# A change to a kernel

A Trainium2 kernel in Tile. Each change is traced through the code before it is run; then its result is given, and at the end why.

## The inputs

From the reference program:

~~~python
D_MODEL = 1024
BATCH = 1
SEQ = 256
DEPTH = 2
RWKV_HEADS = 8
RWKV_HEAD_DIM = 64
RWKV_WIDTH = RWKV_HEADS * RWKV_HEAD_DIM
DECAY_LORA = 64
ICLR_LORA = 64
GATE_LORA = 128
RWKV_GN_EPS = 64e-5
RWKV_COLS = 3 * RWKV_WIDTH + DECAY_LORA + ICLR_LORA + GATE_LORA
RWKV_SPLITS = (RWKV_WIDTH, 2 * RWKV_WIDTH, 3 * RWKV_WIDTH, 3 * RWKV_WIDTH + DECAY_LORA, 3 * RWKV_WIDTH + DECAY_LORA + ICLR_LORA)
NSA_Q_HEADS = 8
NSA_KV_HEADS = 2
NSA_GROUP = NSA_Q_HEADS // NSA_KV_HEADS
NSA_HEAD_DIM = 64
NSA_WIDTH = NSA_Q_HEADS * NSA_HEAD_DIM
CMP_STRIDE = 16
CMP_BLOCK = 2 * CMP_STRIDE
CMP_HIDDEN = 256
SEL_BLOCK = 64
SEL_TOPK = 16
WINDOW = 512
Q_BLOCK = 128
FORCE_SCORE = 1e4
NEG_INF = -1e30
ROPE_THETA = 500000.0
ROPE_DIM = NSA_HEAD_DIM // 4
KV_COLS = 6 * NSA_KV_HEADS * NSA_HEAD_DIM
NSA_GATE_COLS = 3 * NSA_Q_HEADS
MERGE_COLS = 2 * D_MODEL
IN_COLS = RWKV_COLS + NSA_WIDTH + KV_COLS + NSA_GATE_COLS + MERGE_COLS
N_EXPERTS = 16
N_GROUPS = 4
TOP_K = 2
D_EXPERT = 512
~~~

The reference program's inputs, by name, type and shape:

~~~text
x: float32 [1, 256, 1024]
c: float32 [1, 1024]
w_ada: float32 [2, 1024, 6144]
b_ada: float32 [2, 6144]
norm_g: float32 [2, 2, 1024]
w_in: float32 [2, 1024, 5144]
b_in: float32 [2, 5144]
rwkv_mu: float32 [2, 1792]
rwkv_w0: float32 [2, 512]
rwkv_w2: float32 [2, 64, 512]
rwkv_a0: float32 [2, 512]
rwkv_a2: float32 [2, 64, 512]
rwkv_g2: float32 [2, 128, 512]
rwkv_k_k: float32 [2, 512]
rwkv_k_a: float32 [2, 512]
rwkv_r_k: float32 [2, 8, 64]
rwkv_gn_g: float32 [2, 512]
rwkv_gn_b: float32 [2, 512]
qk_norm_g: float32 [2, 4, 64]
cmp_pos: float32 [2, 2, 32, 64]
cmp_w1: float32 [2, 2, 2048, 256]
cmp_w2: float32 [2, 2, 256, 64]
w_up_rwkv: float32 [2, 512, 1024]
w_up_nsa: float32 [2, 512, 1024]
w_out: float32 [2, 1024, 1024]
router_w: float32 [1024, 16]
router_b: float32 [16]
exp_w_gate: float32 [2, 16, 1024, 512]
exp_w_up: float32 [2, 16, 1024, 512]
exp_w_down: float32 [2, 16, 512, 1024]
~~~

## The kernel

This version passes the check below. Parts that the changes do not touch are left out, as marked.

~~~python
import itertools
import math
from contextlib import ExitStack, contextmanager
import numpy as np
import concourse.bass as bass
import concourse.tile as tile
from concourse import mybir
from concourse._compat import with_exitstack
F32 = mybir.dt.float32
F32R = mybir.dt.float32r
I32 = mybir.dt.int32
AF = mybir.ActivationFunctionType
ALU = mybir.AluOpType
AX = mybir.AxisListType
T = 256
D = 1024
L = 2
NK = D // 128
NE = 16
NPAIR = NE // 2
ORDER = (0, 1, 6, 7, 2, 3, 4, 5)
CAP = 64
LATER = 0
PW = (2,)
STEPS = "a p0 p1 a i0 a i1 k c0 a b p2 a i2 c1 h a p3 a i3 c2 a c3 a q z m4 r"
MS, MP, MQ = 0, 0, 0
XB = 4
RA_N, RB_N, RC_N = 3, 5, 6
NEG = -1e30
TINY = float(np.finfo(np.float32).tiny)
DEC = 0.5 * math.exp(-0.5)
GELU_C = math.sqrt(2.0 / math.pi)
MAGIC = float(0x5F3759DF)
V_ADA, V_NG, V_BIN, V_MU, V_W0, V_A0, V_KK, V_KA, V_RK, V_GNG, V_GNB, V_BM, V_C = (
    0, 48, 64, 78, 92, 96, 100, 104, 108, 112, 116, 120, 136)
NV = 144
C_ID, C_B64, C_TRI, C_SM, C_AM, C_CM, C_B8, C_LM = 0, 128, 256, 384, 640, 896, 1024, 1152
C_BM, C_DJ, C_IO, C_RM, C_LOW, C_COS, C_SIN, C_CC, C_CS, C_RI = (
    1536, 1552, 1560, 1816, 2072, 2088, 2104, 2120, 2128, 2136)
C_ST = 2138
NCST = 2170
R_B, R_G = 0, 1304
NR = 1304 + 256
M_WA, M_G2, M_C2, M_CP, M_WG = 0, 512, 1024, 1280, 1312
NM = 1312 + 192
def _rope(pos):
    inv = np.power(np.float32(500000.0), -np.arange(8, dtype=np.float32) * np.float32(2.0) / np.float32(16))
    ang = pos.astype(np.float32)[:, None] * inv[None, :].astype(np.float32)
    return np.cos(ang).astype(np.float32), np.sin(ang).astype(np.float32)
def _constants():
# ... lines 51 to 81 left out
    c[:32, C_CC:C_CC + 8] = np.tile(co, (2, 1))
    c[:32, C_CS:C_CS + 8] = np.tile(si, (2, 1))
# ... lines 84 to 88 left out
def tile_trunk(ctx: ExitStack, tc: tile.TileContext, a: dict, layers=L, dump=None):
    nc = tc.nc
    ve, ac, po, pe, sp = nc.vector, nc.scalar, nc.gpsimd, nc.tensor, nc.sync
    dump = dump or (lambda *x: None)
    cst = ctx.enter_context(tc.tile_pool(name="cst", bufs=1))
    ringa = ctx.enter_context(tc.tile_pool(name="ringa", bufs=RA_N, reuse_waits="tile"))
    ringd = ctx.enter_context(tc.tile_pool(name="ringd", bufs=1, reuse_waits="tile"))
    lay = ctx.enter_context(tc.tile_pool(name="lay", bufs=1))
    tn = ctx.enter_context(tc.tile_pool(name="tn", bufs=2))
    phase = {}
    def psum_phase(name, **bufs):
        if phase:
            phase["stack"].close()
        phase["stack"] = ExitStack()
        phase["pool"] = phase["stack"].enter_context(
            tc.tile_pool(name="ps" + name, bufs=2, space=bass.MemoryType.PSUM, reuse_waits="tile"))
        phase["bufs"] = bufs
    def ps(tag):
        return phase["pool"].tile([128, 512], F32, name="ps_" + tag, tag=tag, bufs=phase["bufs"][tag])
    C = cst.tile([128, NCST], F32, name="C")
    ac.dma_start(C[:, 0:128], a["cst"][:, 0:128])
    ident = C[:, C_ID:C_ID + 128]
    ones = cst.tile([128, 128], F32, name="ones")
    ve.memset(ones, 1.0)
    mhalf = cst.tile([128, 1], F32, name="mhalf")
    ve.memset(mhalf, -0.5)
    xT = cst.tile([128, NK, T], F32, name="xT")
    crow = cst.tile([128, D], F32, name="crow")
    rw = cst.tile([128, NK * NE + NE], F32, name="rw")
    @contextmanager
    def later(n):
        tc.cur_priority += n
        yield
        tc.cur_priority -= n
    def load(name, *idx, pool=None):
        w = (pool or ringa).tile([128, 2048], F32, name="w", tag="w")
        src = a[name]
        for i in idx:
            src = src[i]
        sp.dma_start(w, src)
        return w
    def rsqrt_n(x, n, pool, parts=128):
        it = pool.tile([128, n], I32, name="rs_i", tag=f"rs_i{n}")[:parts]
        h = pool.tile([128, n], F32, name="rs_h", tag=f"rs_h{n}")[:parts]
        t = pool.tile([128, n], F32, name="rs_t", tag=f"rs_t{n}")[:parts]
# ... lines 134 to 137 left out
        for i in range(3):
            ve.tensor_mul(t, y, y)
            ve.tensor_mul(t, t, h)
            y2 = pool.tile([128, n], F32, name="rs_y", tag=f"rs_y{n}_{i % 2}")[:parts]
            ve.scalar_tensor_tensor(y2, t, 1.5, y, op0=ALU.add, op1=ALU.mult)
            y = y2
        return y
    def rsqrt(x, n, pool, parts=128):
        if n not in PW:
            return rsqrt_n(x, n, pool, parts)
        y = pool.tile([128, n], F32, name="rs", tag=f"rs{n}")[:parts]
        po.tensor_tensor(y, x, mhalf[:parts].to_broadcast([parts, n]), op=ALU.pow)
        return y
    def bc(ap, shape):
        return ap.to_broadcast(shape)
    def load_vec(l):
        v = lay.tile([128, NV], F32, name="vec", tag="vec", bufs=2)
        ac.dma_start(v, a["vec"][l])
        return v
    def ada_begin(v):
        cs = lay.tile([128, NK], F32, name="cs", tag="cs")
        ac.activation(cs, v[:, V_C:V_C + 8], AF.Tanh, scale=0.5)
        ve.tensor_scalar(cs, cs, 0.5, 0.5, op0=ALU.mult, op1=ALU.add)
        ve.tensor_mul(cs, cs, v[:, V_C:V_C + 8])
        return cs
    def ada_piece(l, ci, mod, v):
        for r in range(2):
            w = load("ada", l, ci, r, pool=ringd).rearrange("p (j k) -> p j k", j=2)
            for j in range(2):
                o = 4 * ci + 2 * r + j
                ve.tensor_tensor_reduce(w[:, j, :], w[:, j, :], crow, 1.0, 0.0, op0=ALU.mult, op1=ALU.add,
                                        accum_out=mod[:, o:o + 1])
        ve.tensor_add(mod[:, ci * 4:ci * 4 + 4], mod[:, ci * 4:ci * 4 + 4], v[:, V_ADA + ci * 4:V_ADA + ci * 4 + 4])
    def sumsq(p, d, sq):
        ac.activation(sq, xT[:, d, :], AF.Square)
        for tt in range(2):
            pe.matmul(p[:, tt * 128:tt * 128 + 128], lhsT=sq[:, tt * 128:tt * 128 + 128], rhs=ones,
                      start=(d == 0 and tt == 0), stop=(d == NK - 1), skip_group_check=True)
    def norm_rs(p):
        ms = tn.tile([128, 2], F32, name="ms", tag="ms")
        ve.tensor_scalar(ms, p[:, 0:256:128], 1.0 / D, 1e-6, op0=ALU.mult, op1=ALU.add)
        return rsqrt(ms, 2, tn)
    def norm_gain(v, which, mod, sc0):
        G = tn.tile([128, NK], F32, name="ng", tag="ng")
        ve.scalar_tensor_tensor(G, mod[:, sc0:sc0 + 8], 1.0, v[:, V_NG + 8 * which:V_NG + 8 * which + 8],
                                op0=ALU.add, op1=ALU.mult)
        return G
    def rs_rows(rs):
        rx = tn.tile([128, 2, 128], F32, name="rx", tag="rx", bufs=1)
        ve.tensor_copy(rx, bc(rs.unsqueeze(2), [128, 2, 128]))
        pr = ps("tr")
        for tt in range(2):
            pe.transpose(pr[:, tt * 128:tt * 128 + 128], rx[:, tt, :], ident)
        r = lay.tile([128, T], F32, name="rsb", tag="rsb")
        ac.activation(r, pr[:, 0:T], AF.Copy)
        return r
    def norm_apply(hT, pr, G, mod, sh0):
        for k in range(NK):
            h = hT[:, k, 0:T]
            ve.scalar_tensor_tensor(h, xT[:, k, :], G[:, k:k + 1], pr[:, 0:T], op0=ALU.mult, op1=ALU.mult)
            ac.activation(h, h, AF.Identity, bias=mod[:, sh0 + k:sh0 + k + 1])
    def split(hi, lo, x):
        ac.activation(hi, x, AF.Copy)
        ve.tensor_sub(lo, x, hi.bitcast(F32))
    def split_w(pool, w):
        wh, wl = [pool.tile([128, NK, 128], F32R, name=f"w2{i}", tag=f"w2{i}") for i in range(2)]
        split(wh, wl, w)
        return wh, wl
    def mm3(out, w2, x2, ks=range(NK)):
        for k in ks:
            for i, j in ((0, 0), (1, 0), (0, 1)):
                pe.matmul(out, lhsT=w2[i][:, k, :], rhs=x2[j][:, k, :], start=(k == ks[0] and not (i or j)),
                          stop=(k == ks[-1] and j == 1), skip_group_check=True)
    persist = {}
    psum_phase("A0", mm=2, tr=2, rw=2, sq=1, rc=1)
    v = load_vec(0)
    sp.dma_start(xT, a["x"])
    cs = ada_begin(v)
    pss = ps("sq")
    for k in range(NK):
        sq = tn.tile([128, T], F32, name="nt1", tag="nt1")
        sumsq(pss, k, sq)
    persist["pr"] = rs_rows(norm_rs(pss))
    mod = lay.tile([128, 48], F32, name="mod", tag="mod", bufs=2)
    with tc.tile_pool(name="start", bufs=8, reuse_waits="tile") as start:
        csx = start.tile([128, NK, 32], F32, name="csx", tag="csx", bufs=1)
        ve.tensor_copy(csx, bc(cs.unsqueeze(2), [128, NK, 32]))
        part = start.tile([128, 1], F32, name="part", tag="part", bufs=1)
        ve.memset(part, 1.0 / 32)
        for ci in range(4):
            p = ps("mm")
            for r in range(2):
                w = load("ada0", ci, r, pool=start)
                for j in range(4):
                    pe.matmul(p[32 * j:32 * j + 32, :], lhsT=csx[:, 4 * r + j], rhs=w[:, 512 * j:512 * j + 512],
                              start=(r == 0), stop=(r == 1), skip_group_check=True)
            rows_ = start.tile([128, 512], F32, name="adar", tag="adar", bufs=2)
# ... lines 235 to 241 left out
    with tc.tile_pool(name="silu", bufs=1) as silu:
        t = silu.tile([128, D], F32, name="t")
# ... lines 244 to 247 left out
    for l in range(layers):
        mod, v = persist["mod"], persist["vec"]
        todo = [(l, ci, mod, v) for ci in range(4, 12)]
        if l + 1 < layers:
            mod2, v2 = lay.tile([128, 48], F32, name="mod", tag="mod", bufs=2), load_vec(l + 1)
            persist["mod"], persist["vec"] = mod2, v2
            todo += [(l + 1, ci, mod2, v2) for ci in range(4)]
        hT = lay.tile([128, NK, T + 1], F32, name="hT", tag="hT")
        norm_apply(hT, persist["pr"], norm_gain(v, 0, mod, 8), mod, 0)
        dump(f"h{l}", hT[:, :, 0:T])
        P = ExitStack()
        wk = P.enter_context(tc.tile_pool(name=f"wk{l}", bufs=1, reuse_waits="tile"))
        row = wk.tile([128, NR], F32, name="row")
        mis = wk.tile([128, NM], F32, name="mis")
# ... lines 262 to 266 left out
        hv = wk.tile([128, 8], F32, name="hv")
        ve.tensor_scalar(hv, v[:, V_W0:V_W0 + 8], 0.5, None, op0=ALU.mult)
        hka = wk.tile([128, 8], F32, name="hka")
        ve.tensor_scalar(hka[:, 0:4], v[:, V_KA:V_KA + 4], 0.5, None, op0=ALU.mult)
        ve.tensor_scalar(hka[:, 4:8], v[:, V_KA:V_KA + 4], -0.5, 1.0, op0=ALU.mult, op1=ALU.add)
        omu = wk.tile([128, 28], F32, name="omu")
        ve.tensor_scalar(omu[:, 0:14], v[:, V_MU:V_MU + 14], -1.0, 1.0, op0=ALU.mult, op1=ALU.add)
        ve.tensor_mul(omu[:, 14:28], omu[:, 0:14], v[:, V_BIN:V_BIN + 14])
        hbm = wk.tile([128, 16], F32, name="hbm")
        ve.tensor_scalar(hbm, v[:, V_BM:V_BM + 16], 0.5, None, op0=ALU.mult)
        yaT = wk.tile([128, 4, T], F32, name="yaT")
        ybT = wk.tile([128, 4, T], F32, name="ybT")
        win = persist.pop("win", {})
        def wcol(ci, l=l, win=win):
            if ci not in win:
                win[ci] = load("win", l, ci).rearrange("p (k n) -> p k n", k=NK)
            return win[ci]
        NA = ExitStack()
        nka = NA.enter_context(tc.tile_pool(name=f"nka{l}", bufs=1, reuse_waits="tile", side="right"))
        RP = ExitStack()
        rk3 = RP.enter_context(tc.tile_pool(name=f"ri{l}", bufs=1, reuse_waits="tile", side="right"))
        rk2 = RP.enter_context(tc.tile_pool(name=f"rk{l}", bufs=1, reuse_waits="tile", side="right"))
        RQ = ExitStack()
        rk1 = RQ.enter_context(tc.tile_pool(name=f"rp{l}", bufs=1, reuse_waits="tile"))
        def rt(shape, name, bufs=1, dt=F32):
            return (rk3 if name in ("Xs", "TT", "Tm", "Al") else rk2).tile([128] + shape, dt, name=name, tag=name, bufs=bufs)
        def rp(shape, name, bufs=1, dt=F32):
            return rk1.tile([128] + shape, dt, name=name, tag=name, bufs=bufs)
        def proj(col, j, out):
            ci, o = col
            w = wcol(ci)
            p = ps("mm")
            for k in range(NK):
                pe.matmul(p[:, 0:T], lhsT=w[:, k, o:o + 128], rhs=hT[:, k, 0:T], start=(k == 0), stop=(k == NK - 1))
            pb = rp([T + 1], "pb", 2)
            po.memset(pb[:, 0:1], 0.0)
            ac.activation(pb[:, 1:T + 1], p[:, 0:T], AF.Identity, bias=v[:, V_BIN + j:V_BIN + j + 1])
            t = rp([T], "pbt")
            ac.activation(t, p[:, 0:T], AF.Identity, scale=omu[:, j:j + 1], bias=omu[:, 14 + j:15 + j])
            ve.scalar_tensor_tensor(out, pb[:, 0:T], v[:, V_MU + j:V_MU + j + 1], t, op0=ALU.mult, op1=ALU.add)
# ... lines 307 to 309 left out
        TL = rp([2, T], "TL")
# ... lines 311 to 329 left out
        def prep(p):
# ... lines 331 to 348 left out
            GP = rt([4, 65], "GP", 2)
# ... lines 350 to 361 left out
            ve.tensor_scalar(s4, pss[:, 0:256:64], 1e-24, None, op0=ALU.max)
            rn = rsqrt(s4, 4, tn)
            rx = rp([T], "sq").rearrange("p (a d) -> p a d", a=4)
            ve.tensor_copy(rx, bc(rn.unsqueeze(2), [128, 4, 64]))
# ... lines 366 to 375 left out
            BK = rp([4, 128], "BK", 1)
# ... lines 377 to 379 left out
            AR, AT, RB = ARs[p % 2], ATs[p % 2], RBs[p % 2]
# ... lines 381 to 393 left out
            SC = rt([4, 256], "SC", 2)
# ... lines 395 to 407 left out
            UV = rt([4, 128], "UV", 2)
# ... lines 409 to 417 left out
        def inverse(p, AR, AT, RB, SC, UV, bkt, GP, gT, bon):
# ... lines 419 to 428 left out
            AB = rt([8, 4, 8], "AB", 1)
            ac.activation(AB.rearrange("p s c t -> p (s c t)"), pab[:, 0:256], AF.Copy)
            X = rt([4, 8], "X", 2)
# ... lines 432 to 436 left out
            TT = rt([4, 128], "TT", 2)
# ... lines 438 to 444 left out
            for li in range(3):
# ... lines 446 to 456 left out
                if li < 2:
                    Tm, TTn = rt([4, 128], "Tm", 2), rt([4, 128], "TT", 2)
                    ve.tensor_sub(TTn, TT, p24)
                    TT = TTn
# ... lines 461 to 463 left out
                    ac.activation(Tm.rearrange("p c n -> p (c n)"), p1, AF.Copy)
                else:
                    for h in range(2):
                        s = slice(64 * h, 64 * h + 64)
                        ve.tensor_sub(TTd[s], TT[s, :, s], p24[s, :, s])
            return TTd
        def chain(p, TTd, AR, AT, RB, SC, UV, bkt, GP, gT, bon):
            S = None
            pRY, pUS = ps("sq"), ps("rc")
            pR, pY = pRY[:, 0:256], pRY[:, 256:512]
            for c in range(4):
# ... lines 475 to 486 left out
                if c < 3:
# ... lines 488 to 492 left out
                    if c:
                        ve.tensor_add(Sn, S, pS[:, 0:64])
                        ve.tensor_scalar(Sn, Sn, GP[:, c, 64:65], None, op0=ALU.mult)
                    else:
                        ve.tensor_scalar(Sn, pS[:, 0:64], GP[:, c, 64:65], None, op0=ALU.mult)
                for h in range(2):
# ... lines 499 to 504 left out
                if c < 3:
                    S = Sn
# ... lines 507 to 516 left out
            ve.tensor_scalar(var, var, 1.0 / 64, 64e-5, op0=ALU.mult, op1=ALU.add)
            rstd = rsqrt(var, 4, tn)
            po.tensor_mul(yc, yc, rstd.unsqueeze(2).to_broadcast([128, 4, 64]))
            pyt = pUS[:, 256:512]
# ... lines 521 to 530 left out
        def ada_step():
            if todo:
                ada_piece(*todo.pop(0))
        merged = iter(range(16))
        def merges(n, h2=None):
            for j in itertools.islice(merged, n):
                w = wcol(12 + j // 2)
                p = ps("sq" if h2 and j % 3 == 2 else "mm")
                o = 128 * (j % 2)
                if h2:
                    mm3(p[:, 0:T], split_w(wsp, w[:, :, o:o + 128]), h2)
                else:
                    for k in range(NK):
                        pe.matmul(p[:, 0:T], lhsT=w[:, k, o:o + 128], rhs=hT[:, k, 0:T], start=(k == 0), stop=(k == NK - 1))
                ac.activation(mth[:, j, :], p[:, 0:T], AF.Tanh, scale=0.5, bias=hbm[:, j:j + 1])
        def nt(shape, name, bufs=1, dt=F32, pool=None):
            return (pool or nka).tile([128] + shape, dt, name=name, tag=name, bufs=bufs)
        QK = nt([2, 12, 64], "QK")
        KC = nt([2, 256], "KC")
        VS = nt([2, 2, 128], "VS")
        GT = nt([2, 24], "GT")
        def tok(tt, w, n, p, po_):
            for k in range(NK):
                pe.matmul(p[:, po_:po_ + n], lhsT=hT[:, k, tt * 128:tt * 128 + 128], rhs=w[:, k, 0:n],
                          start=(k == 0), stop=(k == NK - 1), skip_group_check=True)
        def rows2(o, n):
            return row[:, o:o + n].unsqueeze(1).to_broadcast([128, 2, n])
# ... lines 558 to 560 left out
        KCZ = nt([2, 32], "KCZ")
        VC = nt([4, 64], "VC")
        gv = row[:, R_G:R_G + 256].rearrange("p (i d) -> p i d", i=4)
        def rms_rope(x, parts, n, gains, cosv, sinv, name):
# ... lines 565 to 568 left out
            ve.tensor_scalar(ss, ss, 1.0 / 64, 1e-6, op0=ALU.mult, op1=ALU.add)
            rs = rsqrt(ss, n, tn, parts)
            ve.tensor_mul(x, x, rs.unsqueeze(2).to_broadcast([parts, n, 64]))
            for sl, g in gains:
                m = len(range(*sl.indices(n)))
                ve.tensor_mul(x[:, sl, :], x[:, sl, :], g.unsqueeze(1).to_broadcast([parts, m, 64]))
            t = nt([4, n, 8], name + "rt")[:parts]
# ... lines 576 to 582 left out
        def compressed():
            p = ps("mm")
            for tt in range(2):
                tok(tt, wcol(7), 256, p, 256 * tt)
            ve.tensor_add(KC, p.rearrange("p (a n) -> p a n", a=2), rows2(R_B, 256))
            p = ps("mm")
            for tt in range(2):
                tok(tt, wgt, 24, p, 24 * tt)
            ve.tensor_add(GT, p[:, 0:48].rearrange("p (a n) -> p a n", a=2), rows2(R_B + 1280, 24))
            ac.activation(GT, GT, AF.Tanh, scale=0.5)
            ve.tensor_scalar(GT, GT, 0.5, 0.5, op0=ALU.mult, op1=ALU.add)
        def blocks():
            for i in range(2):
# ... lines 596 to 604 left out
                for g in range(2):
                    for q in range(2):
                        src = kv4[64 * g:64 * g + 64, :, :, q]
                        e = ve if q == 0 else po
                        e.tensor_copy(blk[64 * q:64 * q + 64, 0:8, g, 0:15], src[:, :, 0:15])
                        e.tensor_copy(blk[64 * q:64 * q + 64, 8:16, g, 0:15], src[:, :, 1:16])
                ve.tensor_add(blk[:, :, :, 0:15], blk[:, :, :, 0:15],
                              cpos[:, i, :].unsqueeze(2).unsqueeze(3).to_broadcast([128, 16, 2, 15]))
        def project():
            for br in range(2):
                p = ps("mm")
                for tt in range(2):
                    tok(tt, wcol(8 + br), 256, p, 256 * tt)
# ... lines 618 to 621 left out
            for i in range(2):
                p = ps("mm")
                for tt in range(2):
                    tok(tt, wcol(10 + i), 256, p, 256 * tt)
                ve.tensor_add(QK[:, :, 4 * i:4 * i + 4, :].rearrange("p a h d -> p a (h d)"),
                              p.rearrange("p (a n) -> p a n", a=2), rows2(R_B + 768 + 256 * i, 256))
        def hidden_rows():
            for i in range(2):
                blk = blks[i]
                wc = [load("cmp", l, i, r).rearrange("p (k n) -> p k n", k=8) for r in range(2)]
                ph = ps("mm")
                for k in range(4):
                    for j in range(4):
# ... lines 635 to 671 left out
        def rotate():
            for tt in range(2):
                cv = C[:, C_COS + 8 * tt:C_COS + 8 * tt + 8].unsqueeze(1).to_broadcast([128, 12, 8])
                sv = C[:, C_SIN + 8 * tt:C_SIN + 8 * tt + 8].unsqueeze(1).to_broadcast([128, 12, 8])
                rms_rope(QK[:, tt], 128, 12, ((slice(0, 8), gv[:, 0]), (slice(8, 10), gv[:, 2]), (slice(10, 12), gv[:, 3])),
                         cv, sv, "q")
            for hp in range(0, 4, 2):
                p = ps("tr")
                for i in range(2):
                    for tt in range(2):
                        pe.transpose(p[:, i * 256 + tt * 128:i * 256 + tt * 128 + 128],
                                     QK[:, tt, 2 * (hp + i):2 * (hp + i) + 2, :].rearrange("p h d -> p (h d)"), ident)
                ac.activation(qT[:, hp:hp + 2, :].rearrange("p a t -> p (a t)"), p, AF.Copy)
        st, inv = {}, {}
        for step in STEPS.split():
            n = int(step[1:]) if step[1:] else 0
            if step[0] == "a":
                ada_step()
            elif step[0] == "p":
                st[n] = prep(n)
                if n == 1:
                    sp.dma_start(row, a["row"][l:l + 1, :].to_broadcast([128, NR]))
                    if l == 0:
                        sp.dma_start(rw, a["router"])
                if n == 3:
                    RQ.close()
                    mg = P.enter_context(tc.tile_pool(name=f"mg{l}", bufs=1, reuse_waits="tile"))
                    mth = mg.tile([128, 16, T], F32, name="mth")
            elif step[0] == "i":
                inv[n] = inverse(n, *st[n])
            elif step[0] == "c":
                chain(n, inv[n], *st[n])
            elif step[0] == "k":
                compressed()
            elif step[0] == "b":
                blocks()
            elif step[0] == "q":
                project()
            elif step[0] == "h":
                hidden_rows()
            elif step[0] == "z":
                compress()
            elif step[0] == "r":
                rotate()
            elif step[0] == "m":
                merges(n)
        dump(f"ya{l}", yaT)
        RP.close()
        wsp = P.enter_context(tc.tile_pool(name=f"wsp{l}", bufs=2, reuse_waits="tile"))
        HS = ExitStack()
        hsp = HS.enter_context(tc.tile_pool(name=f"hsp{l}", bufs=1, reuse_waits="tile"))
        h2 = [hsp.tile([128, NK, T], F32R, name=f"h2{i}") for i in range(2)]
        for k in range(NK):
            split(h2[0][:, k, :], h2[1][:, k, :], hT[:, k, 0:T])
        NP = ExitStack()
        nkb = NP.enter_context(tc.tile_pool(name=f"nkb{l}", bufs=1, reuse_waits="tile", side="right"))
        def nt(shape, name, bufs=1, dt=F32):
            return nkb.tile([128] + shape, dt, name=name, tag=name, bufs=bufs)
        merges(MQ, h2)
        KZ = nt([2, 2, 2, T], "KZ")
        PcT = nt([2, T], "PcT")
        po.memset(KZ, 0.0)
        p = ps("tr")
        for br in range(2):
            for tt in range(2):
                pe.transpose(p[:, br * 256 + tt * 128:br * 256 + tt * 128 + 128],
                             QK[:, tt, 8 + 2 * br:10 + 2 * br, :].rearrange("p h d -> p (h d)"), ident)
        pk = p.rearrange("p (b t) -> p b t", b=2)
        for g in range(2):
            ve.tensor_copy(KZ[0:64, g, 0], pk[64 * g:64 * g + 64])
            ac.activation(KZ[64:128, g, 1], pk[64 * g:64 * g + 64], AF.Copy)
        GT4 = GT.rearrange("p a (h b) -> p a h b", b=3)
        ppc = ps("tr")
        for qt in range(2):
            p = ps("tr")
            for h in range(8):
                pe.matmul(p[:, 32 * h:32 * h + 32], lhsT=qT[:, h // 2, qt * 128:qt * 128 + 128], rhs=KCZ[:, h % 2, :],
                          start=True, stop=True)
            sc = nt([2, 4, 32], "csc", 2)
            cm = C[:, C_CM + 64 * qt:C_CM + 64 * qt + 64].rearrange("p (g n) -> p g n", g=2).unsqueeze(2)
            ve.tensor_add(sc, p[:, 0:256].rearrange("p (g r n) -> p g r n", g=2, r=4), cm.to_broadcast([128, 2, 4, 32]))
            s8 = sc.rearrange("p g r n -> p (g r) n")
            mx = nt([8], "cmx")
            ve.tensor_reduce(mx, s8, axis=AX.X, op=ALU.max)
            ve.tensor_sub(s8, s8, mx.unsqueeze(2).to_broadcast([128, 8, 32]))
            ac.activation(s8, s8, AF.Exp, scale=0.125)
            sm_ = nt([8], "csm")
            ve.tensor_reduce(sm_, s8, axis=AX.X, op=ALU.add)
            ve.tensor_scalar(sm_, sm_, TINY, None, op0=ALU.max)
            ve.reciprocal(sm_, sm_)
            ve.scalar_tensor_tensor(sm_, sm_, C[:, C_RI + qt:C_RI + qt + 1], GT4[:, qt, :, 0], op0=ALU.mult, op1=ALU.mult)
            ve.tensor_mul(s8, s8, sm_.unsqueeze(2).to_broadcast([128, 8, 32]))
            for g in range(2):
                pe.transpose(ppc[:, g * 256 + qt * 128:g * 256 + qt * 128 + 128],
                             sc[:, g].rearrange("p r n -> p (r n)"), ident)
        ac.activation(PcT.rearrange("p g t -> p (g t)"), ppc, AF.Copy)
        for g in range(2):
            E = []
            for qt in range(2):
                n = 128 * (qt + 1)
                S_ = nt([4, 2, n], f"S{qt}", 2)
                mx = nt([4, 2], "mx", 2)
                am = C[:, C_AM + 128:C_AM + 256] if qt == 0 else C[:, C_AM:C_AM + 256]
                for r in range(4):
                    h = 4 * g + r
                    p = ps("rw" if r % 2 else "tr")
                    p3 = p[:, 0:2 * n].rearrange("p (b k) -> p b k", b=2)
                    pe.matmul(p3, lhsT=qT[:, h // 2, qt * 128:qt * 128 + 128], rhs=KZ[:, g, h % 2, :, 0:n],
# ... lines 780 to 785 left out
                for r in range(4):
                    for b in range(2):
                        ac.activation(S_[:, r, b, 0:n], S_[:, r, b, 0:n], AF.Exp, scale=0.125, bias=mx[:, r, b:b + 1],
                                      accum_out=sm_[:, r, b:b + 1])
                ve.tensor_scalar(sm_, sm_, TINY, None, op0=ALU.max)
                ve.reciprocal(sm_, sm_)
                ve.tensor_mul(sm_, sm_, GT4[:, qt, 4 * g:4 * g + 4, 1:3])
                for r in range(4):
                    for b in range(2):
                        ve.tensor_scalar(S_[:, r, b, 0:n], S_[:, r, b, 0:n], sm_[:, r, b:b + 1], None, op0=ALU.mult)
                E.append(S_)
                merges(MS, h2)
            for hp in range(2):
                merges(MP, h2)
                ada_step()
                pts = []
                for i in range(2):
                    r = 2 * hp + i
                    PT = nt([2, 384], "PT", 2)
                    for b in range(2):
                        p = ps("rw" if b else "tr")
                        pe.transpose(p[:, 0:128], E[0][:, r, b, 0:128], ident)
                        pe.transpose(p[:, 128:256], E[1][:, r, b, 0:128], ident)
                        pe.transpose(p[:, 256:384], E[1][:, r, b, 128:256], ident)
                        (ac.activation(PT[:, b, :], p[:, 0:384], AF.Copy) if b else
                         ve.tensor_copy(PT[:, b, :], p[:, 0:384]))
                    pts.append(PT)
                po_ = ps("rc")
                for b in range(2):
                    for i in range(2):
                        pe.matmul(po_[64 * i:64 * i + 64, 0:256], lhsT=VS[:, 0, b, 64 * g:64 * g + 64],
                                  rhs=pts[i][:, b, 0:256], start=(b == 0), stop=False, skip_group_check=True)
                    for i in range(2):
                        pe.matmul(po_[64 * i:64 * i + 64, 128:256], lhsT=VS[:, 1, b, 64 * g:64 * g + 64],
                                  rhs=pts[i][:, b, 256:384], start=False, stop=False, skip_group_check=True)
                for i in range(2):
                    pe.matmul(po_[64 * i:64 * i + 64, 0:256], lhsT=VC[:, 2 * hp + i, :], rhs=PcT[:, g, :],
                              start=False, stop=True, skip_group_check=True)
                ac.activation(ybT[:, 2 * g + hp, :], po_[:, 0:256], AF.Copy)
        dump(f"yb{l}", ybT)
        merges(16, h2)
        while todo:
            ada_step()
        HS.close()
        NP.close()
        NA.close()
        E_ = ExitStack()
        ringb = E_.enter_context(tc.tile_pool(name=f"ringb{l}", bufs=RB_N, reuse_waits="tile", side="right"))
        mx_ = P.enter_context(tc.tile_pool(name=f"mx{l}", bufs=1, reuse_waits="tile"))
        y2, m2 = [[mx_.tile([128, NK, T], F32R, name=f"{n}2{i}") for i in range(2)] for n in "ym"]
        gmh = wk.tile([128, NK], F32, name="gmh")
        ve.tensor_scalar(gmh, mod[:, 16:24], 0.5, None, op0=ALU.mult)
        wu = [load("up", l, i, pool=ringb).rearrange("p (k n) -> p k n", k=4) for i in range(4)]
        wo = [load("wout", l, q, pool=ringb).rearrange("p (k n) -> p k n", k=NK) for q in range(4)]
        chunks = [(2 * q + e, m, r) for q in ORDER for m in range(3) for r in range(2) for e in range(2)]
        loaded = {}
        slots = [ringa] * RA_N + [ringb] * RB_N + [ringd]
        first = len(slots)
        def fetch(upto):
            while len(loaded) < min(upto, len(chunks)):
                i = len(loaded)
                c = chunks[i]
                loaded[c] = load("exp", l, *c, pool=slots[i % len(slots)])
        fetch(first)
        for k in range(4):
            split(y2[0][:, k, :], y2[1][:, k, :], yaT[:, k, :])
            split(y2[0][:, 4 + k, :], y2[1][:, 4 + k, :], ybT[:, k, :])
        for j in range(NK):
            p = ps("mm")
            w2 = [wsp.tile([128, NK, 128], F32R, name=f"w2{i}", tag=f"w2{i}") for i in range(2)]
            for i in range(2):
                ks = slice(4 * i, 4 * i + 4)
                split(w2[0][:, ks], w2[1][:, ks], wu[2 * (j // 4) + i][:, :, (j % 4) * 128:(j % 4) * 128 + 128])
                mm3(p[:, i * 256:i * 256 + 256], w2, y2, range(4 * i, 4 * i + 4))
            m1, m = [mx_.tile([128, T], F32, name=f"m{i}", tag=f"m{i}", bufs=2) for i in range(2)]
            ve.scalar_tensor_tensor(m1, mth[:, 2 * j, :], 1.0, p[:, 0:256], op0=ALU.add, op1=ALU.mult)
            ve.scalar_tensor_tensor(m, mth[:, 2 * j + 1, :], 1.0, p[:, 256:512], op0=ALU.add, op1=ALU.mult)
            po.tensor_add(m, m, m1)
            split(m2[0][:, j, :], m2[1][:, j, :], m)
        G2 = norm_gain(v, 1, mod, 32)
        xg = lay.tile([128, NK, T + 1], F32, name="hT", tag="hT")
        ve.tensor_copy(xg[:, :, T], mod[:, 24:32])
        bg = E_.enter_context(tc.tile_pool(name=f"bg{l}", bufs=1, reuse_waits="tile", side="right"))
        ht = bg.tile([128, 2, D], F32, name="ht", tag="ht")
        pss, pL = ps("sq"), ps("rc")
        for d in range(NK):
            w = wo[d // 2]
            p = ps("mm")
            mm3(p[:, 0:T], split_w(wsp, w[:, :, (d % 2) * 128:(d % 2) * 128 + 128]), m2)
            ve.scalar_tensor_tensor(xT[:, d, :], p[:, 0:T], gmh[:, d:d + 1], xT[:, d, :], op0=ALU.mult, op1=ALU.add)
            sq = tn.tile([128, T], F32, name="nt1", tag="nt1")
            sumsq(pss, d, sq)
            ve.tensor_scalar(xg[:, d, 0:T], xT[:, d, :], G2[:, d:d + 1], None, op0=ALU.mult)
            pe.matmul(pL[0:16, 0:T + 1], lhsT=rw[:, 16 * d:16 * d + 16], rhs=xg[:, d, :], start=(d == 0), stop=(d == NK - 1))
            if d % 2:
                p = ps("tr")
                for i in range(2):
                    for tt in range(2):
                        pe.transpose(p[:, tt * 256 + i * 128:tt * 256 + i * 128 + 128],
                                     xg[:, d - 1 + i, tt * 128:tt * 128 + 128], ident)
                (ac.activation(ht[:, :, d * 128 - 128:d * 128 + 128], p.rearrange("p (a n) -> p a n", a=2), AF.Copy))
        P.close()
        dump(f"xm{l}", xT)
        mo = E_.enter_context(tc.tile_pool(name=f"mo{l}", bufs=1, reuse_waits="tile"))
        def mt(shape, name, bufs=1, dt=F32):
            return mo.tile([128] + shape, dt, name=name, tag=name, bufs=bufs)
        gfh = mt([NK], "gfh")
        ve.tensor_scalar(gfh, mod[:, 40:48], 0.5, None, op0=ALU.mult)
        rs = norm_rs(pss)
        lg = mt([384], "lg")
        ve.tensor_copy(lg[0:16, 0:T], pL[0:16, 0:T])
        ve.tensor_copy(lg[0:16, T:384], pL[0:16, T:T + 1].to_broadcast([16, 128]))
        pl = ps("tr")
        for i in range(3):
            pe.transpose(pl[:, 16 * i:16 * i + 16], lg[0:16, 128 * i:128 * i + 128], ident[0:16, 0:16])
        lb = mt([16], "lb")
        ac.activation(lb, pl[:, 32:48], AF.Copy)
        sco = mt([2, 16], "sco")
        for tt in range(2):
            ve.scalar_tensor_tensor(sco[:, tt], pl[:, 16 * tt:16 * tt + 16], rs[:, tt:tt + 1], lb, op0=ALU.mult, op1=ALU.add)
        ac.activation(sco, sco, AF.Tanh, scale=0.5)
        ve.tensor_scalar(sco, sco, 0.5, 0.5, op0=ALU.mult, op1=ALU.add)
        hth = mt([2, D], "hth", dt=F32R)
        htl = lay.tile([128, NK, T + 1], F32R, name="htl", tag="hT").rearrange("p k t -> p (k t)")[:, 0:2 * D].rearrange(
            "p (a n) -> p a n", a=2)
        for tt in range(2):
            ac.activation(hth[:, tt], ht[:, tt], AF.Copy, scale=rs[:, tt:tt + 1])
            ac.activation(ht[:, tt], ht[:, tt], AF.Copy, scale=rs[:, tt:tt + 1])
            po.tensor_sub(htl[:, tt], ht[:, tt], hth[:, tt].bitcast(F32))
        ssc = mt([2, 16], "ssc")
        ve.tensor_add(ssc, sco, rw[:, 128:144].unsqueeze(1).to_broadcast([128, 2, 16]))
        g8 = ssc.rearrange("p a (g i) -> p (a g) i", i=4)
        pr6 = mt([8, 6], "pr6")
        ve.tensor_add(pr6[:, :, 0:3], g8[:, :, 0:3], g8[:, :, 1:4])
        ve.tensor_add(pr6[:, :, 3:5], g8[:, :, 0:2], g8[:, :, 2:4])
        ve.tensor_add(pr6[:, :, 5:6], g8[:, :, 0:1], g8[:, :, 3:4])
        gs = mt([2, 4], "gs")
        ve.tensor_reduce(gs.rearrange("p a g -> p (a g)"), pr6, axis=AX.X, op=ALU.max)
        def ranks(x, m, name):
            xi, xj = x.unsqueeze(3).to_broadcast([128, m, 4, 4]), x.unsqueeze(2).to_broadcast([128, m, 4, 4])
            gt, eq = mt([m, 4, 4], name + "gt"), mt([m, 4, 4], name + "eq")
            ve.tensor_tensor(gt, xj, xi, op=ALU.is_gt)
            ve.tensor_tensor(eq, xj, xi, op=ALU.is_equal)
            low = C[:, C_LOW:C_LOW + 16].rearrange("p (i j) -> p i j", i=4).unsqueeze(1).to_broadcast([128, m, 4, 4])
            ve.tensor_mul(eq, eq, low)
            ve.tensor_add(gt, gt, eq)
            r = mt([m, 4], name + "rk")
            ve.tensor_reduce(r, gt, axis=AX.X, op=ALU.add)
            return r
        gr = ranks(gs, 2, "g")
# ... lines 936 to 962 left out
        cnt = [nc.values_load(cni[0:1, 16 + q:17 + q], min_val=0, max_val=T) for q in range(NPAIR)]
        psum_phase(f"M{l}", mm=4, tr=2, rw=2)
        OH, OW = mt([2, 256], "OH", dt=F32R), mt([2, 2, 64], "OW")
        ohTs, ohTx = [mt([T], f"ohT{i}", dt=F32R) for i in range(2)], mt([2, T], "ohTx", dt=F32R)
# ... lines 967 to 970 left out
        xeB = bg.tile([128, 2, D], F32, name="xeB", tag="ht").rearrange("p a n -> p (a n)").rearrange("p (k t) -> p k t", k=NK)
        xes = [xeA, xeB]
        iota = C[:, C_IO:C_IO + 256]
        def gather(xe):
            for kq in range(4):
                p = ps("rw")
                for k in range(2):
                    kk_ = 2 * kq + k
                    for i, h in enumerate((hth, htl)):
                        for tt in range(2):
                            pe.matmul(p[:, k * 256:k * 256 + 256], lhsT=h[:, tt, kk_ * 128:kk_ * 128 + 128], rhs=OH[:, tt],
                                      start=(i == 0 and tt == 0), stop=(i == 1 and tt == 1), skip_group_check=True)
                for k in range(2):
                    kk_ = 2 * kq + k
                    ac.activation(xe[:, kk_, 0:T], p[:, k * 256:k * 256 + 256], AF.Identity, bias=mod[:, 24 + kk_:25 + kk_])
        def gather4(e0, xe):
            for tt in range(2):
                ve.tensor_tensor(OH[:, tt].rearrange("p (e s) -> p e s", e=4),
                                 iota[:, 0:64].unsqueeze(1).to_broadcast([128, 4, 64]),
                                 rkp[:, tt, e0:e0 + 4].unsqueeze(2).to_broadcast([128, 4, 64]), op=ALU.is_equal)
            gather(xe)
        def places(cols, sw, put):
            for tt in range(2):
                for i, (e, s0) in enumerate(cols):
                    ve.tensor_scalar(OW[:, tt, i], iota[:, s0:s0 + 64], rkp[:, tt, e:e + 1], wt[:, tt, e:e + 1],
                                     op0=ALU.is_equal, op1=ALU.mult)
            pw = ps("tr")
            for tt in range(2):
                pe.transpose(pw[:, tt * 128:tt * 128 + 128], OW[:, tt].rearrange("p e s -> p (e s)"), ident)
            ve.tensor_reduce(sw, pw[:, 0:T], axis=AX.X, op=ALU.add)
            for out, sl in put:
                ve.tensor_scalar(out, pw[sl, 0:T], 0.0, None, op0=ALU.is_gt)
        def gated(p_g, p_u, sw, parts):
            h = hs[0:parts]
            ac.activation(h, p_g, AF.Tanh, scale=0.5)
            ve.scalar_tensor_tensor(h, h, 1.0, p_g, op0=ALU.add, op1=ALU.mult)
            ve.scalar_tensor_tensor(h, p_u, sw[0:parts], h, op0=ALU.mult, op1=ALU.mult)
            p = ps("tr")
            for f in range(4):
                pe.transpose(p[:, f * parts:f * parts + parts], h[:, f * 128:f * 128 + 128], ident[0:parts, 0:parts])
            hsT = hsTs[parts == 64]
            ac.activation(hsT.rearrange("p f s -> p (f s)"), p[:, 0:4 * parts], AF.Copy)
            return hsT
        def split_y(p, o):
            split(yh[:, o:o + 512], yl[:, o:o + 512], p)
        def scatter(cols, pss=None):
            for dj in range(0, NK, 2):
                p = ps("rw")
                for i in range(2):
                    o, ohT = cols[dj + i]
                    for j, y in enumerate((yh, yl)):
                        pe.matmul(p[:, i * 256:i * 256 + 256], lhsT=y[:, o:o + 128], rhs=ohT, start=(j == 0), stop=(j == 1),
                                  skip_group_check=True)
                for i in range(2):
                    d = dj + i
                    ve.scalar_tensor_tensor(xT[:, d, :], p[:, i * 256:i * 256 + 256], gfh[:, d:d + 1], xT[:, d, :],
                                            op0=ALU.mult, op1=ALU.add)
                    if pss is not None:
                        sumsq(pss, d, tn.tile([128, T], F32, name="nt1", tag="nt1"))
        def hidden(i):
            e0, xe = 2 * ORDER[i], xes[(i // 2) % 2]
            pg, pu = ps("mm"), ps("mm")
            for m, p in ((0, pg), (1, pu)):
                for k in range(NK):
                    for e in range(2):
                        w = loaded[e0 + e, m, k // 4].rearrange("p (k n) -> p k n", k=4)
                        o = 128 * (i % 2) + 64 * e
                        pe.matmul(p[64 * e:64 * e + 64, :], lhsT=xe[:, k, o:o + 64], rhs=w[:, k % 4, :],
                                  start=(k == 0), stop=(k == NK - 1), skip_group_check=True)
            return gated(pg, pu, sws[i % 2], 128)
        def down(i, hsT):
            e0 = 2 * ORDER[i]
            p2 = [ps("mm"), ps("mm")]
            for f in range(4):
                for n in range(2):
                    for e in range(2):
                        w = loaded[e0 + e, 2, f // 2].rearrange("p (k n) -> p k n", k=2)
                        pe.matmul(p2[n][64 * e:64 * e + 64, :], lhsT=hsT[:, f, 64 * e:64 * e + 64],
                                  rhs=w[:, f % 2, n * 512:n * 512 + 512], start=(f == 0), stop=(f == 3), skip_group_check=True)
            for n in range(2):
                split_y(p2[n], 512 * n)
        def extra(i, xe, again=False):
            for e in (2 * ORDER[i], 2 * ORDER[i] + 1):
                n = nc.values_load(cni[0:1, e:e + 1], min_val=0, max_val=T)
                with tc.If(n > CAP):
                    wl = {(m, r): load("exp", l, e, m, r, pool=ringc) if again else loaded[e, m, r]
                          for m in range(3) for r in range(2)}
                    for tt in range(2):
                        ve.tensor_scalar(OH[:, tt], iota, rkp[:, tt, e:e + 1], None, op0=ALU.is_equal)
                    gather(xe)
                    def block(b):
                        po.memset(ohTx.bitcast(F32), 0.0)
                        lo, hi = slice(0, 64), slice(64, 128)
                        places(((e, 64 * b), (e, 64 * b)), sws[2], ((ohTx[lo, 0], lo), (ohTx[hi, 1], hi)))
                        p = ps("mm")
                        for k in range(NK):
                            for m in range(2):
                                w = wl[m, k // 4].rearrange("p (k n) -> p k n", k=4)
                                pe.matmul(p[64 * m:64 * m + 64, :], lhsT=xe[:, k, 64 * b:64 * b + 64], rhs=w[:, k % 4, :],
                                          start=(k == 0), stop=(k == NK - 1), skip_group_check=True)
                        hsT = gated(p[0:64], p[64:128], sws[2], 64)
                        p = ps("mm")
                        for f in range(4):
                            w = wl[2, f // 2].rearrange("p (k n) -> p k n", k=2)
                            for m in range(2):
                                pe.matmul(p[64 * m:64 * m + 64, :], lhsT=hsT[:, f, :], rhs=w[:, f % 2, 512 * m:512 * m + 512],
                                          start=(f == 0), stop=(f == 3), skip_group_check=True)
                        split_y(p, 0)
                        scatter([(128 * (d % 4), ohTx[:, d // 4]) for d in range(NK)])
                    block(1)
                    with tc.If(n > 2 * CAP):
                        block(2)
                        block(3)
        def prepare(i):
            q = ORDER[i]
            places(((2 * q, 0), (2 * q + 1, 0)), sws[i % 2], ((ohTs[i % 2], slice(0, 128)),))
        ringc = E_.enter_context(tc.tile_pool(name=f"ringc{l}", bufs=RC_N, reuse_waits="tile"))
        slots = slots + [ringc] * RC_N
        nring = len(slots)
        gather4(2 * ORDER[0], xes[0])
        prepare(0)
        fetch(nring)
        for i in range(NPAIR):
            last = i == NPAIR - 1
            other = xes[1 - (i // 2) % 2]
            hsT = hidden(i)
            fetch(12 * i + nring + 8 * (i == 0))
            if last and l + 1 < layers:
                persist["win"] = {ci: load("win", l + 1, ci).rearrange("p (k n) -> p k n", k=NK) for ci in range(RA_N)}
            if i:
                with tc.If(cnt[ORDER[i]] > CAP):
                    extra(i, other)
            if last:
                with tc.If(cnt[ORDER[0]] > CAP):
                    extra(0, other, again=True)
            fetch(12 * i + 8 + nring)
            down(i, hsT)
            fetch(12 * i + 12 + nring)
            if not last:
                if i % 2:
                    gather4(2 * ORDER[i + 1], other)
                prepare(i + 1)
            cols = [(128 * d, ohTs[i % 2]) for d in range(NK)]
            if last and l + 1 < layers:
                pss = ps("mm")
                scatter(cols, pss)
                persist["pr"] = rs_rows(norm_rs(pss))
            else:
                scatter(cols)
        E_.close()
        if l + 1 < layers:
            psum_phase(f"A{l + 1}", mm=2, tr=2, rw=2, sq=1, rc=1)
        dump(f"xo{l}", xT)
    sp.dma_start(a["out"], xT)
    phase["stack"].close()
def _layout(inp):
    f = {k: np.asarray(v) for k, v in inp.items()}
    r = {}
    r["x"] = f["x"][0].T.reshape(NK, 128, T).transpose(1, 0, 2)
    def col(v, n):
        return v.reshape(n, 128).T
    vec, rows, mis, win, cmpw, up, out = [], [], [], [], [], [], []
    for l in range(L):
        b = f["b_in"][l]
        bm = b[3096:].reshape(2, 8, 128).transpose(1, 0, 2).reshape(16, 128)
        vec.append(np.concatenate([
            col(f["b_ada"][l], 48), col(f["norm_g"][l].reshape(-1), 16), col(b[:1792], 14), col(f["rwkv_mu"][l], 14),
            col(f["rwkv_w0"][l], 4), col(f["rwkv_a0"][l], 4), col(f["rwkv_k_k"][l], 4), col(f["rwkv_k_a"][l], 4),
            col(f["rwkv_r_k"][l].reshape(-1), 4), col(f["rwkv_gn_g"][l], 4), col(f["rwkv_gn_b"][l], 4), bm.T,
            col(f["c"][0], 8)], axis=1))
# ... lines 1141 to 1162 left out
    r["router"] = np.concatenate([f["router_w"].reshape(NK, 128, NE).transpose(1, 0, 2).reshape(128, NK * NE),
                                  np.broadcast_to(f["router_b"], (128, NE))], axis=1)
    r["exp"] = np.stack([f["exp_w_gate"].reshape(L, NE, 2, 4, 128, 512).transpose(0, 1, 2, 4, 3, 5).reshape(L, NE, 2, 128, 2048),
                         f["exp_w_up"].reshape(L, NE, 2, 4, 128, 512).transpose(0, 1, 2, 4, 3, 5).reshape(L, NE, 2, 128, 2048),
                         f["exp_w_down"].reshape(L, NE, 2, 2, 128, D).transpose(0, 1, 2, 4, 3, 5).reshape(L, NE, 2, 128, 2048)],
# ... lines 1168 to 1170 left out
def kernel(**inputs):
# ... lines 1172 to 1175 left out
    a = {k[3:]: nc.dram_tensor(k, v.shape, mybir.dt.from_np(v.dtype), kind="ExternalInput").ap() for k, v in arrays.items()}
    w_out = a.pop("out")
    a["wout"] = w_out
    a["out"] = nc.dram_tensor("y", (128, NK, T), F32, kind="ExternalOutput").ap()
# ... lines 1180 to 1185 left out
~~~

## The check

Each version is built for the chip and then run in the instruction-level simulator with its race detector on. The run must end, and the outputs must be finite and agree with the reference within bounds. A version can fail by a data race, a semaphore race, a deadlock, NaN or inf, wrong values, a read of memory that it has not written, or a refusal by the build. The simulator fills memory that was never written with NaN and refuses most reads of bytes that still belong to an earlier tile. Tile gives a tile its slot at its first write; tiles of one tag take their slots in the order in which the code first writes them, while other ready work may be reordered; a deadlock over slots is found when the kernel is built.

## Change 1, to the kernel above

~~~diff
--- before.py
+++ after.py
@@ -717,8 +717,8 @@
                 merges(n)
         dump(f"ya{l}", yaT)
         RP.close()
-        wsp = P.enter_context(tc.tile_pool(name=f"wsp{l}", bufs=2, reuse_waits="tile"))
         HS = ExitStack()
+        wsp = HS.enter_context(tc.tile_pool(name=f"wsp{l}", bufs=2, reuse_waits="tile"))
         hsp = HS.enter_context(tc.tile_pool(name=f"hsp{l}", bufs=1, reuse_waits="tile"))
         h2 = [hsp.tile([128, NK, T], F32R, name=f"h2{i}") for i in range(2)]
         for k in range(NK):
@@ -831,22 +831,24 @@
         NA.close()
         E_ = ExitStack()
         ringb = E_.enter_context(tc.tile_pool(name=f"ringb{l}", bufs=RB_N, reuse_waits="tile", side="right"))
+        bg = E_.enter_context(tc.tile_pool(name=f"bg{l}", bufs=1, reuse_waits="tile", side="right"))
+        U = ExitStack()
+        wsp = U.enter_context(tc.tile_pool(name=f"wsu{l}", bufs=2, reuse_waits="tile", side="right"))
+        mm_ = U.enter_context(tc.tile_pool(name=f"mm{l}", bufs=1, reuse_waits="tile", side="right"))
         mx_ = P.enter_context(tc.tile_pool(name=f"mx{l}", bufs=1, reuse_waits="tile"))
-        y2, m2 = [[mx_.tile([128, NK, T], F32R, name=f"{n}2{i}") for i in range(2)] for n in "ym"]
-        gmh = wk.tile([128, NK], F32, name="gmh")
+        y2, m2 = [[p_.tile([128, NK, T], F32R, name=f"{n}2{i}") for i in range(2)] for n, p_ in (("y", mx_), ("m", mm_))]
+        gmh = tn.tile([128, NK], F32, name="gmh", tag="gmh")
         ve.tensor_scalar(gmh, mod[:, 16:24], 0.5, None, op0=ALU.mult)
         wu = [load("up", l, i, pool=ringb).rearrange("p (k n) -> p k n", k=4) for i in range(4)]
         wo = [load("wout", l, q, pool=ringb).rearrange("p (k n) -> p k n", k=NK) for q in range(4)]
         chunks = [(2 * q + e, m, r) for q in ORDER for m in range(3) for r in range(2) for e in range(2)]
         loaded = {}
-        slots = [ringa] * RA_N + [ringb] * RB_N + [ringd]
-        first = len(slots)
+        slots = []
         def fetch(upto):
             while len(loaded) < min(upto, len(chunks)):
                 i = len(loaded)
                 c = chunks[i]
                 loaded[c] = load("exp", l, *c, pool=slots[i % len(slots)])
-        fetch(first)
         for k in range(4):
             split(y2[0][:, k, :], y2[1][:, k, :], yaT[:, k, :])
             split(y2[0][:, 4 + k, :], y2[1][:, 4 + k, :], ybT[:, k, :])
@@ -862,10 +864,14 @@
             ve.scalar_tensor_tensor(m, mth[:, 2 * j + 1, :], 1.0, p[:, 256:512], op0=ALU.add, op1=ALU.mult)
             po.tensor_add(m, m, m1)
             split(m2[0][:, j, :], m2[1][:, j, :], m)
+        P.close()
+        ringc = E_.enter_context(tc.tile_pool(name=f"ringc{l}", bufs=RC_N, reuse_waits="tile"))
+        slots += [ringa] * RA_N + [ringd] + [ringc] * RC_N + [ringb] * RB_N
+        nring = len(slots)
+        fetch(nring)
         G2 = norm_gain(v, 1, mod, 32)
         xg = lay.tile([128, NK, T + 1], F32, name="hT", tag="hT")
         ve.tensor_copy(xg[:, :, T], mod[:, 24:32])
-        bg = E_.enter_context(tc.tile_pool(name=f"bg{l}", bufs=1, reuse_waits="tile", side="right"))
         ht = bg.tile([128, 2, D], F32, name="ht", tag="ht")
         pss, pL = ps("sq"), ps("rc")
         for d in range(NK):
@@ -884,7 +890,7 @@
                         pe.transpose(p[:, tt * 256 + i * 128:tt * 256 + i * 128 + 128],
                                      xg[:, d - 1 + i, tt * 128:tt * 128 + 128], ident)
                 (ac.activation(ht[:, :, d * 128 - 128:d * 128 + 128], p.rearrange("p (a n) -> p a n", a=2), AF.Copy))
-        P.close()
+        U.close()
         dump(f"xm{l}", xT)
         mo = E_.enter_context(tc.tile_pool(name=f"mo{l}", bufs=1, reuse_waits="tile"))
         def mt(shape, name, bufs=1, dt=F32):
@@ -1084,12 +1090,8 @@
         def prepare(i):
             q = ORDER[i]
             places(((2 * q, 0), (2 * q + 1, 0)), sws[i % 2], ((ohTs[i % 2], slice(0, 128)),))
-        ringc = E_.enter_context(tc.tile_pool(name=f"ringc{l}", bufs=RC_N, reuse_waits="tile"))
-        slots = slots + [ringc] * RC_N
-        nring = len(slots)
         gather4(2 * ORDER[0], xes[0])
         prepare(0)
-        fetch(nring)
         for i in range(NPAIR):
             last = i == NPAIR - 1
             other = xes[1 - (i // 2) % 2]
~~~

### Trace

1. The diff, hunk by hunk.
- Hunk 1: `wsp{l}` (bufs=2, tags `w20`, `w21`) moves from stack `P` to `HS` and closes at `HS.close()`.
- Hunk 2: `bg` opens earlier on `E_` (right). New stack `U` holds `wsu{l}` (rebinding `wsp`) and `mm{l}` (right). `m2` moves to `mm_`, `gmh` to `tn`. `slots` starts empty and `fetch(first)` is removed.
- Hunk 3: `P.close()` moves ahead of the output-projection loop. `ringc` opens there, `slots` becomes ringa×3, ringd, ringc×6, ringb×5, and `fetch(nring)` is issued there.
- Hunk 4: the old `P.close()` becomes `U.close()`.
- Hunk 5: the late `ringc` opening and `fetch(nring)` are removed.

2. Pool nesting. Left side: `wk`, `mg` (P), `wsp`, `hsp` (HS, closed in reverse order), `mx` (P), P closed, then `ringc`, `mo` (E_). Right side: `ringb`, `bg`, `wsu`, `mm`, with U closing `mm` then `wsu`. `E_.close()` pops `mo`, `ringc`, `bg`, `ringb`, last in first out on each side.

3. Is `wsp` used after HS closes? `merges(16, h2)` stands before `HS.close()`. The `j` and `d` loops come after `wsp = U.enter_context(...)` and take `wsu`, which lives until `U.close()`, after the `d` loop.

4. Is a tile of P read after the early close? From the early close to the end of the `d` loop the code uses `wo` (ringb), `m2` (`mm_`), `gmh` (`tn`), `G2` (`tn`), `xg` (`lay`), `ht` (`bg`), `rw` and `xT` (`cst`), `mod`, `v` (`lay`). None belongs to `wk`, `mg` or `mx`. `y2`, `mth`, `yaT`, `ybT` are last read in the `j` loop or before it. `gmh` is written by `ve.tensor_scalar(gmh, mod[:, 16:24], ...)` before its first read. `m2[:, j]` is written for j=0..7 before `mm3(..., m2)`.

5. Space, in KiB per partition. Permanent: C 8.5, ones 0.5, xT 8, crow 4, rw 0.6, ringa 24, ringd 8, lay about 11, tn about 4.5, in all about 69.
- `j` loop: wk (row 6.1, mis 5.9, yaT and ybT 8, any tiles in lines 262 to 266 unseen) 20 or more, mg 16, mx 16+4, ringb 40, bg 8, wsu 16, mm 16. The total is about 205. The old version held the same tiles here, with wsp and m2 on the left and `bg` opened before `P.close()`. The peak is moved, not grown.
- `d` loop: 69 + ringc 48 + ringb 40 + bg 8 + wsu 16 + mm 16 = 197, below the roughly 208 usable by the Trainium skill page "SBUF — State Buffer".
- Expert phase: `mo` sits above `ringc` instead of below, with an equal sum.

6. Chunk-to-pool map, `slots[i % 15]`. Residues 0–2 go to ringa (3 slots), 3 to ringd (1), 4–9 to ringc (6), 10–14 to ringb (5). Each pool has as many residues as slots, so chunk i needs the slot freed by chunk i−15 unless another load enters that pool. 96 chunks exist, 12 per pair. Within a pair, offsets 0–7 are gate and up (read by `hidden`), and 8–11 are down.

7. The early `fetch(15)` and ringb. The order of first writes is wu0..3, wo0..3, chunks 10..14. wu0..3 and wo0 take the five slots. wo1..3 wait for three `wu` releases in the `j` loop, which needs no later DMA. Chunk 10 takes the last `wu` slot. Chunks 11..14 wait for wo0..3, released at d=1,3,5,7. Does the `d` loop need an SP DMA queued behind those? It issues no `load`, and all `wo` loads precede the fetch in code. This chain drains. Chunks 0–3 find ringa and ringd free, because `wcol` and `ada_step` readers finished earlier.

8. Main loop, fetch targets. For i=0: `fetch(0+15+8)=23` loads 15..22, needing 0..7 free. `hidden(0)` reads them, and `extra(0)` is deferred with `again=True`. After `down(0)`, `fetch(27)` needs 8..11, read by `down(0)`. For i=3: `fetch(51)` is already met. After `extra(3)`, `fetch(59)` needs 36..43, read by `hidden(3)` and `extra(3)`. After `down`, `fetch(63)` needs 44..47. For i=6: `fetch(95)` needs up to 79, and `fetch(99)` is capped at 96, so chunk 95 needs 80, read by `down(6)`. These distances hold for any arrangement of the 15 entries of `slots`.

9. The extra loads on the last trip depend on the arrangement. Pair 7 holds chunks 84..95, residues 9,10,11,12,13,14,0,1,2,3,4,5.
- ringa holds 90, 91, 92. Chunk 92 is offset 8, a down weight, as 92−84=8.
- ringc holds 84, 94, 95 live. Its other three slots held 81, 82, 83 of pair 6 and are free. Chunks 94 and 95 are offsets 10 and 11: `(e, m=2, r=1)`.
- The old map was ringa 0–2, ringb 3–7, ringd 8, ringc 9–14. There ringc held 84..89, all gate or up weights, and the down chunks 93..95 sat in ringb.

10. `persist["win"]` loads three tiles into ringa after `hidden(7)`. Two take the slots of 90 and 91, released after `extra(7)`. The third waits on chunk 92, read by `down(7)`. The map of ringa is unchanged by the diff, so this wait existed already and is not what the change alters.

11. `extra(0, other, again=True)` runs inside `tc.If(cnt[ORDER[0]] > CAP)`, before `down(7)` in code. It builds `wl = {(m, r): load("exp", l, e, m, r, pool=ringc) ...}`, six tiles of tag `w`. Must all six be live together? `block(1)` reads `wl[m, k // 4]` for m=0,1 and `wl[2, f // 2]`, which is all six. Then `with tc.If(n > 2 * CAP): block(2); block(3)` reads all six again. No tile is released before the sixth is written, so six slots are needed, equal to `RC_N = 6`.

12. How many are free at that point? Chunk 84 is released after `hidden(7)` and `extra(7)`. With the three idle slots that gives four. Chunks 94 and 95 are read by `w = loaded[e0 + e, 2, f // 2]` for f=2,3 in `down(7, hsT)`. Loads five and six of `wl` need exactly those slots.

13. Can `down(7)` run first and free them? It stands after the `If` in code, and an `If` block is scheduled as one unit that outside instructions do not interleave with. Moving it ahead is also constrained by data: `down(7)` writes `yh`, `yl` through `split_y` and takes `ps("mm")` tiles, whose first writes follow code order behind the `ps("mm")` tiles inside `block`. So `down(7)` waits for a PSUM slot after `block(1)`'s tiles. `block(1)`'s second `ps("mm")` tile needs `wl[2, 0]` and `wl[2, 1]`, the fifth and sixth loads. Those wait for 94 and 95 to be released by `down(7)`. The cycle closes. In the old map all six ringc tiles were released by `extra(7)`, before the reload.

14. The cycle is structural and independent of the token counts, since slots are allocated when the kernel is built. It arises in layer 0 and again in layer 1.

15. Lines 936 to 962 and 967 to 970 are left out. The finding does not rest on them.

16. Weighing. Nesting, lifetimes and the early fetch close cleanly in steps 2 to 8. Space is near the limit in the `j` loop but not grown, so a refusal for space is only possible. The ringc cycle of steps 11 to 13 follows from printed lines on every schedule. The forecast is a slot deadlock found at build, at the `again=True` reload into `ringc`.

Verdict before the run: it deadlocks (chance of passing: 7 in 100).

### Result

The version deadlocked.

~~~text
DeadlockException: Deadlock detected!
Tile w_9877 (needed by I-9878, InstDMACopy from kernel.py::128) is waiting for a slot of tag 'w' (without tag= or offset=, a tile's tag is its name) of pool 'ringd' (bufs=1); all of that tag's slots are held by w_8367.
Tile w_9078 (needed by I-9062, BassTileConditionalBlock from kernel.py::1106) is waiting for a slot of tag 'w' (without tag= or offset=, a tile's tag is its name) of pool 'ringc0' (bufs=6); only 2 of that tag's slots are held (by w_8369, w_8393), but this control-flow block can't start until as many are free as its body uses.
Tile w_8479 (needed by I-8480, InstDMACopy from kernel.py::128) is waiting for a slot of tag 'w' (without tag= or offset=, a tile's tag is its name) of pool 'ringa' (bufs=3); all of that tag's slots are held by w_8365, w_8475, w_8477.
If the tiles on a line above must be live at the same time, raise bufs= for their tag or give some of them another tag.
  line 1182, in kernel: with tile.TileContext(nc) as tc:
~~~

## Trying a fix

Steps 9 to 13 found it: w_8369 and w_8393 are chunks 94 and 95, holding 2 of ringc0's 6 slots until `down(7)`, while the `again=True` body needs six. The ringd and ringa lines wait behind the same `down(7)`. The map needs pair 7's down chunks outside ringc.

~~~diff
--- before.py
+++ after.py
@@ -867,5 +867,5 @@
         P.close()
         ringc = E_.enter_context(tc.tile_pool(name=f"ringc{l}", bufs=RC_N, reuse_waits="tile"))
-        slots += [ringa] * RA_N + [ringd] + [ringc] * RC_N + [ringb] * RB_N
+        slots += [ringa] * RA_N + [ringb] * RB_N + [ringd] + [ringc] * RC_N
         nring = len(slots)
         fetch(nring)
~~~

Ringc takes residues 9 to 14, so on the last trip it holds chunks 84 to 89, all gate or up, free after `hidden(7)` and `extra(7)`. Chunks 92 to 95 sit in ringa and ringb. The early fetch now puts chunks 3 to 7 behind wu and wo releases, none of which needs a later load. Pool sizes stay the same. A race hidden by the deadlock remains the main risk. Chance of passing: 85 in 100.

The patched version passed the check.

The patched version passes the check; it was not run on a chip. That confirms the cure of the slot deadlock, with no race reported in that run. It keeps the early `P.close()`, the early `ringc` and the single `fetch(nring)`, and gives up only the change's pool order, so five chunks bound for `ringb` now precede those of `ringd` and `ringc` in the list. By the code, `ringd` and two `ringb` entries ahead of the `ringc` entries should also do; this was not tested.

## Why change 1 failed

Here the conditional block could start only when all six of `ringc0`'s slots were free; the message puts it as "until as many are free as its body uses". A tile that such a block waits for must therefore not be one whose last reader is ordered behind the block.

The original kernel met this rule: `ringc` had residues 9 to 14, chunks 84 to 89 on the last trip, all gate or up weights, last read before the reload.

On a chip. The build stops while the instructions are being ordered, so no program exists and nothing reaches a chip.

The trace in hindsight. Steps 9, 11 and 12 decided it: two down chunks in `ringc`, six slots needed, four free. Step 13's first reason, the `If` block as one unit, fits the message. Its picture of the fifth and sixth loads waiting inside a running block does not: by the message the block does not start at all. That `down(7)` comes behind the block, because its `ps("mm")` tiles are first written after the block's, is not named there but follows from the order of first writes within a tag. Step 5 rested on estimated pool sizes and left-out tiles; the patched version keeps the same pools and passes, which settles the doubt about space. Its sentence that the old version held the same tiles in the `j` loop is wrong by `bg`, which the old version opened only after that loop; the old version held `bg` and the pools of `P` together in the `d` loop. Step 10's `ringa` wait appears in the message, but the patched version leaves it and passes, so it is no fault of its own. The trace did not mention the `ringd` wait, likely on chunk 93.

To carry over. When a change reorders the list that maps prefetched chunks to ring pools, recompute which chunks each pool still holds at every `tc.If` whose body loads into that pool. The block cannot start until enough slots are free, so none it needs may be released only by code that is ordered after it.
